# A change to a kernel

A Trainium2 kernel in raw Bass. Each change is traced through the code before it is run; then its result is given, and at the end why.

## The inputs

From the reference program:

~~~python
D_MODEL = 1024
BATCH = 1
SEQ = 256
DEPTH = 1
HEAD_DIM = 64
RWKV_HEADS = 12
RWKV_WIDTH = RWKV_HEADS * HEAD_DIM
DECAY_LORA = 64
ICLR_LORA = 64
GATE_LORA = 128
ATTN_GROUPS = ((128, 1), (512, 4), (2048, 16))
HEADS_PER_GROUP = 4
ATTN_HEADS = HEADS_PER_GROUP * len(ATTN_GROUPS)
ATTN_WIDTH = ATTN_HEADS * HEAD_DIM
ATTN_OUT_WIDTH = HEADS_PER_GROUP * HEAD_DIM
ATTN_BLOCK = 128
ROPE_THETA = 10000.0
D_FF = -(-8 * D_MODEL // (3 * 256)) * 256
SHIFT_WIDTH = 3 * RWKV_WIDTH + DECAY_LORA + ICLR_LORA + GATE_LORA
IN_WIDTH = SHIFT_WIDTH + 3 * ATTN_WIDTH + 2 * D_MODEL
NORM_EPS = 1e-6
GN_EPS = 64e-5
DEPTH_2 = 2
HEAD_DIM_2 = D_MODEL // 16
NSA_HEADS = 8
NSA_KV_GROUPS = 2
FOX_HEADS = 4
MOBA_HEADS = 4
MIX_WIDTH = (NSA_HEADS + FOX_HEADS + MOBA_HEADS) * HEAD_DIM_2
ROPE_DIM = HEAD_DIM_2 // 4
ROPE_THETA_2 = 500000.0
CMP_LEN = 32
CMP_STRIDE = 16
CMP_HIDDEN = 4 * HEAD_DIM_2
SLC_LEN = 64
SLC_TOPN = 8
WIN = 512
MOBA_BLOCK = 256
MOBA_TOPK = 3
QBLOCK = 128
def setup_inputs(seed=0):
    out = dict(first_inputs(seed))
    for name, value in second_inputs(seed + 1).items():
        if name != "x":
            out[name + "_2"] = value
    return out
def setup_inputs(seed=0):
    import zlib
    import numpy as np
    out = dict(_drawn_inputs(seed))
    spreads = {}
    factors = {'g_post_mix': 3.297,
     'w2': 8.0,
     'k_k': 3.583,
     'k_a': 2.856,
     'lnx_w': 4.956,
     'lnx_b': 8.0,
     'g_pre_ffn': 2.757,
     'g_post_ffn': 4.017,
     'norm_g_2': 3.259,
     'b_ada_2': 5.547,
     'fox_fbias_2': 64.0,
     'cmp_pos_2': 6.478}
    for name, (base, spread) in spreads.items():
        noise = np.random.default_rng([zlib.crc32(name.encode()), seed]).standard_normal(out[name].shape)
        drawn = base * np.exp(spread * noise) if base else spread * noise
        out[name] = __import__('jax').numpy.asarray(drawn.astype(out[name].dtype))
    for name, factor in factors.items():
        out[name] = (out[name] * factor).astype(out[name].dtype)
    return out
~~~

## The kernel

This version passes the check below. Parts that the changes do not touch are left out, as marked.

~~~python
import math
from contextlib import ExitStack
import numpy as np
import concourse.bass as bass
from concourse import mybir
F32 = mybir.dt.float32
F32R = mybir.dt.float32r
I32 = mybir.dt.int32
ACT = mybir.ActivationFunctionType
ALU = mybir.AluOpType
AX = mybir.AxisListType
P = 128
D = 1024
S = 256
NT = S // P
# ... lines 16 to 31 left out
CONST_WIDTHS = (
    ("ident", P), ("rope1", P), ("rope2", P), ("swap", P), ("blockones", P), ("ident_stack", HD),
    ("tri", P), ("ones", P), ("causal", S),
# ... lines 35 to 38 left out
PARAM_WIDTHS = (
    ("b_ada1", 48), ("g_norm", 2 * KD), ("g_post", 2 * KD),
    ("final_g", KD), ("mu", SHIFT_TILES), ("w0", 6), ("a0", 6), ("k_k", 6),
# ... lines 42 to 56 left out
def constants():
# ... lines 58 to 80 left out
    put("ones", np.ones((P, P)))
# ... lines 82 to 110 left out
def cols(v):
    return np.asarray(v).reshape(-1, P).T
# ... lines 113 to 117 left out
def rows_chunked(w):
    k, n = w.shape
    return np.ascontiguousarray(w.T.reshape(n // 512, 4, P, k).transpose(0, 2, 1, 3).reshape(n // 512, P, 4 * k))
def layout(inp):
# ... lines 122 to 159 left out
    return {
        "const": const, "params": params, "layers": layers,
        "early": np.concatenate([np.concatenate([g["w2"][0], g["a2"][0]], 0), g["g2"][0], early], 1),
        "x": g["x"][0].reshape(NT, P, D).transpose(1, 0, 2).reshape(P, NT * D),
# ... lines 164 to 197 left out
def build(nc, T, out):
    with ExitStack() as ctx:
# ... lines 200 to 205 left out
        x = sb("x_res", [P, NT, D])
        xn = sb("xn", [P, NT, D])
# ... lines 208 to 220 left out
        stat = sb("stat", [P, 48])
# ... lines 222 to 242 left out
        def K(name, a=0, b=None):
            if name in EARLY_AT:
                at, w = EARLY_AT[name]
                return early[:, at + a:at + (w if b is None else b)]
            at, w = CONST_AT[name]
            return const[:, at + a:at + (w if b is None else b)]
        def PR(name, a=0, b=None):
            at, w = PARAM_AT[name]
            return params[:, at + a:at + (w if b is None else b)]
# ... lines 252 to 266 left out
        v1 = v1.rearrange("p (t n) -> p t n", t=NT)
# ... lines 268 to 307 left out
        v2 = v2.rearrange("p (t n) -> p t n", t=NT)
# ... lines 309 to 317 left out
        ident = K("ident")
        s_params, s_const, s_x, s_lora, s_layers, s_c = (sem(n + "_loaded") for n in ("params", "const", "x", "lora", "layers", "c"))
# ... lines 320 to 344 left out
        c_ready = sem("c_ready")
# ... lines 346 to 475 left out
                           [cm2[:, j * S:(j + 1) * S] for j in range(16)])
        KK_SCALED, KK_SQUARED, KK_SUMMED, KK_CLAMPED, KK_ROOT, KK_INVERTED, KK_DONE = 13, 14, 17, 19, 20, (23, 25, 27), 29
        CM_G, CM_2 = len(T1), len(T1) + len(TG)
        DONE_MIX1, DONE_FFN1, DONE_A, DONE_MIX2, DONE_B, PER_LAYER_DONE = 0, 4, 7, 10, 14, 10
        def split_index(n):
            return n - 1 - (n - 1) // 3
        def since(base, k):
            return base + max(k, 0)
        def behind(base, k):
            return base + k if k > 0 else 0
        UNITS = []
        for t in range(4):
            for branch, ktile, v0 in ((1, 2, 0), (2, 3, 128)):
                for e in range(2):
                    UNITS.append((t, e, 4 + t, ktile, v0 + e * HD, 3 * (t + 4 * e) + branch, None))
        for t in range(2):
            for e in range(2):
                UNITS.append((4 + t, e, 8 + t, 10 + t, 256 + (2 * t + e) * HD, None, 2 * t + e))
        for t in range(2):
            for e in range(2):
                UNITS.append((6 + t, e, 12 + t, 14 + t, 512 + (2 * t + e) * HD, None, None))
        NU = len(UNITS)
        NP = NU // 2
        LAST_OF_PAIR = {u[0]: i // 2 for i, u in enumerate(UNITS)}
        S_BANK, T_BANK, O_BANK = ((2, 3), (0, 1)), (4, 5), (6, 7)
        def half(e):
            return slice(HD * e, HD * e + HD)
        @block.sync
        def _(sp):
            sp.dma_start(params[:], T["params"]).then_inc(s_params, 16)
            released = [None, None]
            def load(g, src, release):
                if released[0]:
                    wait(sp, *released[0])
                n = src.shape[-1]
                sp.dma_start(ring[:, g % 2, 0:n], src).then_inc(slot_full[g % 2], 16)
                released[:] = [released[1], release]
            def ffn_split(g, f, done=None):
                up, dn = 2 * FC * f, FC * f
                def step(c, i=0):
                    sp.wait_ge(up_low, up + 2 * (c - 1) + 2 * i)
                    sp.dma_start(ring[:, (g + c) % 2], T["up"][FC * f + c + i]).then_inc(slot_full[(g + c) % 2], 16)
                    sp.wait_ge(dn_low, dn + c - 1 + i)
                    sp.dma_start(ring_down[:, c % 2], T["down"][FC * f + c + i]).then_inc(down_full[c % 2], 16)
                    if f < ADA_FFNS:
                        m = ADA_PER_FFN * f + c - 2
                        for q in range(4):
                            sp.wait_ge(apart_used, 32 + 4 * (m - 1) + q + 1 + 4 * i)
                            sp.dma_start(ada_slot[:, q], T["ada"][ADA1_CHUNKS - FIRST + m + i, :, q * D:(q + 1) * D]).then_inc(apart_full[q], 16)
                for c in range(2):
                    load(g + c, T["up"][FC * f + c], (up_low, up + 2 * (c + 1)))
                wait(sp, down_done, FC * f)
                if done is not None:
                    sp.wait_ge(bank_full, done)
                for c in range(2):
                    sp.dma_start(ring_down[:, c], T["down"][FC * f + c]).then_inc(down_full[c], 16)
                with sp.Fori(0, FC - 3, 2) as i:
                    step(2, i)
                    step(3, i)
# ... lines 535 to 544 stand in the diff
                load(g + c, T["in1"][c], (cm_full, 4 * (c + 1)) if c < 8 else (tm_full, 2))
# ... lines 546 to 553 stand in the diff
            for c in range(4):
                load(g + c, T["gates1"][c], (cm_full, 32 + 4 * (c + 1)))
            sp.wait_ge(gn_var, 1)
            sp.dma_start(pos_i, T["pos"].broadcast_to([P, S])).then_inc(s_lora, 16)
            sp.dma_start(now[:], T["layers"][0]).then_inc(s_layers, 16)
            load(g + 4, T["w_b"], (ym_full, 8))
            sp.wait_ge(pass_done, PAIRS // 2)
            sp.dma_start(side, T["w_out"][1]).then_inc(side_loaded, 16)
            for c in range(2):
                load(g + 5 + c, T["w_a"][c], (ym_full, 8 + 4 * (c + 1)))
            load(g + 7, T["w_out"][0], (bank_full, 3))
            ffn_split(G_FFN1, 0, DONE_MIX1 + 4)
            for l in range(LAYERS):
                g = G_LAYER + PER_LAYER * l
                ffn_split(g, 1 + 2 * l)
                g += FC
                for c, part in enumerate(IN2_ORDER):
                    a, w = IN2_AT[part], 8 * IN2_WIDTHS[part]
                    used = (cm_full, 48 + 16 * l + 4 * (part + 1)) if part < 4 else (tm_full, 4 + 4 * l + 2 * (part - 3))
                    load(g + c, T["in2"][l, :, a:a + w], used)
                    if c == 1:
                        sp.wait_ge(down_done, FC * (2 + 2 * l))
                        sp.dma_start(side, T["cmp1"][2 * l + 1]).then_inc(side_loaded, 16)
                        sp.wait_ge(apart_used, 32 + 4 * ADA_PER_FFN * (2 * l + 2))
                        sp.dma_start(cmp_side, T["cmp1"][2 * l]).then_inc(cmp_loaded, 16)
                sp.wait_ge(cmp_full, l + 1)
                sp.dma_start(side, T["w_out2"][2 * l + 1]).then_inc(side_loaded, 16)
                load(g + 6, T["w_out2"][2 * l], (bank_full, DONE_MIX2 + PER_LAYER_DONE * l + 3))
                sp.wait_ge(o_ready, 8 * (l + 1))
                sp.dma_start(now[:], T["layers"][l + 1]).then_inc(s_layers, 16)
                ffn_split(g + MIX2_CHUNKS, 2 + 2 * l, DONE_MIX2 + PER_LAYER_DONE * l + 4)
            sp.wait_ge(s_layers, 16 * (LAYERS + 1))
            for t in range(NT):
                sp.wait_ge(y_ready, t + 1)
                sp.dma_start(out[:, t], xn[:, t]).then_inc(s_out, 16)
            sp.wait_ge(s_out, 16 * NT)
        @block.tensor
        def _(pe):
            mm = pe.matmul
            def chunk(g, more=0):
                pe.wait_ge(slot_full[g % 2], full_count(g, more))
                return up_slot(g)
            def transposes(n, t):
                for q in range(2):
                    pe.wait_ge(xn_ready, 3 * n + 1 + (t and 1 + q))
                    for k in range(4 * q, 4 * q + 4):
                        last = pe.transpose(bank[t if q else 6 + t][:, (k % 4) * P:(k % 4 + 1) * P], xn[:, t, k * P:(k + 1) * P], ident)
                    last.then_inc(ht_full, 1)
            def gate_row(n, column, part=range(KD)):
                if part[0] == 0:
                    wait(pe, fin_read, 4 * n)
                for k in part:
                    last = mm(bank[2 + k // 4][:, (k % 4) * P:(k % 4 + 1) * P], column[:, k:k + 1].broadcast_to([P, P]), ident,
                              start=True, stop=True)
                if part[-1] == KD - 1:
                    last.then_inc(row_full, 1)
            def hand_over(n, column, mods, behind_ffn):
                pe.wait_ge(mod_ready, mods)
                if not behind_ffn:
# ... lines 613 to 621 left out
            def ffn_split(f, n):
# ... lines 623 to 660 left out
                def down(c, i=0):
# ... lines 662 to 664 left out
                    for t in range(NT):
# ... lines 666 to 693 left out
            def rotate(table, base, rbase, j):
# ... lines 695 to 699 left out
                mm(bank[6 + r % 2][:, 0:S], K(kind), raw[:, q % 3, 1:S + 1], start=True, stop=True).then_inc(rope_full, 1)
            def channel_major(g, table, base, rbase):
                for j in range(len(table)):
# ... lines 703 to 707 left out
                    if table is T1 and j == KK_SUMMED:
                        pe.wait_ge(sq_ready, 1)
                        for n in range(3):
                            last = mm(bank[n], K("blockones"), norm_kk[:, n * 512:(n + 1) * 512], start=True, stop=True)
# ... lines 712 to 718 left out
            def token_major(g, width, banks):
                w = chunk(g)
                for t in range(NT):
                    token_half(w, width, banks[t], t)
            def project(g, lhs, sides):
                w0 = chunk(g)
                pe.wait_ge(side_loaded, 16 * sides)
                for t in range(NT):
# ... lines 727 to 773 left out
            def rwkv():
# ... lines 775 to 789 left out
                def unit(ps, n):
# ... lines 791 to 802 left out
                    if h == 0:
                        mm(bank[7][:, 0:S], K("blockones"), cs[:, lp], start=True, stop=True)
# ... lines 805 to 927 left out
                for n in range(3):
                    last = mm(bank[n], K("blockones"), ymix[:, n * 512:(n + 1) * 512], start=True, stop=True)
# ... lines 930 to 933 left out
                for n in range(3):
                    last = mm(bank[5 + n], K("blockones"), sq[:, n * 512:(n + 1) * 512], start=True, stop=True)
# ... lines 936 to 958 left out
            def mixer2(l):
# ... lines 960 to 976 left out
                for i in range(2):
                    last = mm(bank[i][:, 0:S], K("swap"), cm2[:, i * S:(i + 1) * S], start=True, stop=True)
# ... lines 979 to 981 left out
                for t in range(NT):
# ... lines 983 to 1009 left out
                mm(bank[2][:, 0:P], lf8[:, 0], K("tri"), start=True, stop=True)
                mm(bank[2][:, P:S], lf8[:, 0], K("ones"), start=True, stop=False, skip_group_check=True)
                mm(bank[2][:, P:S], lf8[:, 1], K("tri"), start=False, stop=True, skip_group_check=True).then_inc(f_full, 1)
# ... lines 1013 to 1019 left out
                for t in range(NT):
# ... lines 1021 to 1027 left out
                def qk(p):
# ... lines 1029 to 1035 left out
                    for qs, ks, at in ((slice(0, P), slice(0, P), 0), (slice(P, S), slice(0, S), P)):
# ... lines 1037 to 1041 left out
                        if both[0][2][6] is not None:
                            for dst, h, u in both:
                                pick = K("fox_row", u[6], u[6] + 1)[h]
                                mm(dst, pick.broadcast_to([HD, P]), f_neg[h, ks], start=False, stop=False, skip_group_check=True)
                            for dst, h, u in both:
                                pick = K("fox_row", u[6], u[6] + 1)[h]
# ... lines 1048 to 1081 left out
                for t in range(NT):
# ... lines 1083 to 1100 left out
                project(g + 6, lambda k, t: o2[:, k * S + t * P:k * S + (t + 1) * P], 2 * l + 3)
            pe.wait_ge(s_const, 16)
            for t in range(NT):
                transposes(0, t)
            wait_ht(0)
            channel_major(G_MIX1, T1, 0, 0)
            pe.wait_ge(kn_clamped, 1)
            token_major(G_MIX1 + 8, 512, (0, 1))
            token_major(G_MIX1 + 9, 256, (2, 3))
            attention1()
            rwkv()
            merge()
            pe.wait_ge(ym_ready, 8)
            pe.wait_ge(row_ready, 1)
            project(G_GATES + 7, lambda k, t: merged[:, k * S + t * P:k * S + (t + 1) * P], 1)
            hand_over(1, mod_gate[:, 1], 2, False)
            ffn_split(0, 1)
            for l in range(LAYERS):
                hand_over(2 + 3 * l, mod_gate[:, 0], 3 + 2 * l, True)
                ffn_split(1 + 2 * l, 2 + 3 * l)
                hand_over(3 + 3 * l, mod_gate[:, 1], 4 + 2 * l, True)
                mixer2(l)
                hand_over(4 + 3 * l, mod_gate[:, 2], 4 + 2 * l, False)
                ffn_split(2 + 2 * l, 4 + 3 * l)
            gate_row(8, PR("final_g"))
        @block.scalar
        def _(act):
            f = F = act.activation
            def to_row(n):
                act.wait_ge(row_full, n + 1)
                f(row[:], psum[:, 2:4, :].rearrange("p b n -> p (b n)"), ACT.Copy).then_inc(row_ready, 1)
            def high_up(f, g, c, h, i=0):
                if h == 0:
                    act.wait_ge(slot_full[(g + c) % 2], full_count(g + c, i))
                wait(act, half_done, 2 * FC * f + 2 * (c - 1) + h + 1 + 2 * i if c else 0)
                F(up_hi[:, h], ring[:, (g + c) % 2, h * 2048:(h + 1) * 2048], ACT.Copy).then_inc(up_high, 1)
            def high_down(f, c, i=0):
                act.wait_ge(down_full[c % 2], 16 * ((6 - c % 2) * f + c // 2 + 1) + 8 * i)
                if c == FC - 1:
                    act.wait_ge(half_done, 2 * FC * f + 2 * c + 2)
                elif c:
                    act.wait_ge(down_done, FC * f + c + i)
                F(up_hi[:, 1] if c == FC - 1 else dn_hi, ring_down[:, c % 2], ACT.Copy).then_inc(dn_high, 1)
            def ffn_split(f, g, following=None):
                def one(c, i=0):
                    if c < FC - 1:
                        high_up(f, g, c + 1, 0, i)
                    elif following is not None:
                        act.wait_ge(half_done, 2 * FC * f + 2 * c + 1)
                        high_up(f + 1, following, 0, 0)
                    act.wait_ge(half_done, 2 * FC * f + 2 * (c + 1) + 2 * i)
                    wait(act, act_ready, FC * f + c + i - 1 if c >= 2 else FC * f)
                    F(silu[:, c % 2], bank[4 + 2 * (c % 2)], ACT.Silu).then_inc(silu_ready, 1)
                    if c < FC - 1:
                        high_up(f, g, c + 1, 1, i)
                    high_down(f, c, i)
                one(0)
                one(1)
                with act.Fori(0, FC - 3, 2) as i:
                    one(2, i)
# ... lines 1161 to 1167 stand in the diff
                            act.wait_ge(s_x, 16)
                        else:
                            act.wait_ge(x_ready, 4 * n - 3 + j)
                        c = slice(j % 2 * 512, (j % 2 + 1) * 512)
                        f(xn[:, t, c], x[:, t, c], ACT.Square, accum_out=stat[:, 20 + j:21 + j]).then_inc(ss_ready, 1)
                    act.wait_ge(ss_ready, 4 * n + 2 * t + 2)
                    act.wait_ge(ms_ready, 2 * n + t + 1)
                    f(stat[:, 4 + t:5 + t], stat[:, 21 + 2 * t:22 + 2 * t], ACT.Sqrt, bias=stat[:, 2 + t:3 + t], scale=1.0 / D).then_inc(sd_ready, 1)
                if not rows:
                    to_row(n)
                    return
                act.wait_ge(mod_ready, mods)
                def modulated(dst, t):
                    for k in range(4):
                        last = f(dst[:, k, t * P:(t + 1) * P], bank[6 + t][:, k * P:(k + 1) * P], ACT.Identity,
                                 bias=mod[:, 24 * sub + k:24 * sub + k + 1], scale=mod_scale[:, sub, k:k + 1])
                    return last
                for t in range(NT):
                    act.wait_ge(ht_full, 4 * n + 2 * t + 1)
                    last = modulated(hT if split_of is None else h_hi, t)
                last.then_inc(ht_act, 1)
                if split_of is not None:
                    high_up(*split_of, 0, 1)
                    for t in range(NT):
                        modulated(hT, t).then_inc(ht_plain, 1)
                if n:
                    to_row(n)
            def channel_major(table, base, qbase, part=range(64)):
                for j, (kind, q, _, dest) in enumerate(table):
                    if j not in part:
                        continue
                    act.wait_ge(cm_full, base + j + 1)
                    if q is not None:
                        wait(act, cm_out, since(qbase, q - 2))
                        dest = raw[:, q % 3, 1:S + 1]
                    f(dest, bank[4 + j % 2][:, 0:S], ACT.Sigmoid if kind == "sigmoid" else ACT.Copy).then_inc(cm_evac, 1)
                    if table is T1 and j == KK_ROOT:
                        act.wait_ge(kn_clamped, 1)
                        f(norm_kk, norm_kk, ACT.Sqrt).then_inc(kn_sqrt, 1)
            def rms_of_output(n, done, downs=None):
                f(stat[:, 31:32], K("ones", 0, 1), ACT.Sqrt)
                for t in range(NT):
                    for j in (2 * t, 2 * t + 1):
                        if j == 3 and downs is not None:
                            act.wait_ge(down_done, downs)
                        else:
                            act.wait_ge(bank_full, done + j + 1)
                        f(xn_flat[:, j * 512:(j + 1) * 512], bank[j], ACT.Square, accum_out=stat[:, 8 + j:9 + j]).then_inc(fss_ready, 1)
                    act.wait_ge(fss_ready, 4 * n + 2 * t + 2)
                    act.wait_ge(fms_ready, 2 * n + t + 1)
                    f(stat[:, 14 + t:15 + t], stat[:, 9 + 2 * t:10 + 2 * t], ACT.Sqrt, bias=stat[:, 12 + t:13 + t], scale=1.0 / D).then_inc(fsd_ready, 1)
            def early_gate(j):
                act.wait_ge(cm_full, CM_G + j + 1)
                f(gate_raw[j], bank[3 if j == 1 else 0][:, 0:S], ACT.Copy).then_inc(cm_evac, 1)
            def attention1():
                def exps(i):
                    act.wait_ge(s1_max, i + 1)
                    c = 2 * (i % 2)
                    for q, (a, b) in enumerate(((0, P), (P, 384))):
# ... lines 1227 to 1241 left out
            def rwkv():
# ... lines 1243 to 1246 left out
                def low_rank(w):
# ... lines 1248 to 1250 left out
                    f(sgw[:, c], b0[:, 0:S], ACT.Sigmoid, bias=PR("w0", w, w + 1))
                    f(iclr[:, c], b1[:, 0:S], ACT.Sigmoid, bias=PR("a0", w, w + 1))
# ... lines 1253 to 1296 left out
                    if beside:
                        turned(ps + 1, 2)
                        turned(ps + 1, 3)
                    for step, z in ((0, 0), (1, 128)):
                        act.wait_ge(m_full, 2 * ps + step + 1)
                        f(state[:, :, step + 1], bank[1 - step][:, z:z + 128].rearrange("p (w n) -> p w n", w=2), ACT.Copy).then_inc(m_ready, 1)
                    act.wait_ge(yc_full, ps + 1)
                    f(ymix[:, ps * 512:(ps + 1) * 512].rearrange("p (w r n) -> p r w n", r=2, n=C),
                      psum[:, 2:4, 0:S].rearrange("p r (w n) -> p r w n", n=C), ACT.Copy).then_inc(pass_done, 1)
                for j in range(8):
                    f(sig[:, j * S:(j + 1) * S], gate_raw[j], ACT.Sigmoid)
                channel_major(TG, CM_G, 0, (8,))
                act.wait_ge(gn_ms, 1)
                f(sq, sq, ACT.Sqrt).then_inc(gn_sd, 1)
            def mixer2(l):
                base, qbase, U = CM_2 + 16 * l, Q1 + Q2 * l, NP * l
                channel_major(T2, base, qbase, range(0, 4))
                for i, (c0, c1) in enumerate(((0, 512), (512, 796))):
                    for t in range(NT):
                        act.wait_ge(tm_full, 4 + 4 * l + 2 * i + t + 1)
                        f(v2[:, t, c0:c1], bank[4 + 2 * i + t][:, 0:c1 - c0], ACT.Copy).then_inc(tm_ready, 1)
                act.wait_ge(tm_ready, 8 + 4 * l)
                f(g2sig, v2[:, :, 768:792], ACT.Exp, scale=-1.0).then_inc(gate_exp, 1)
                act.wait_ge(fx_neg, l + 1)
                f(ftmp[:, 16:24], ftmp[:, 8:16], ACT.Exp).then_inc(fx_exp, 1)
                act.wait_ge(fx_exp, l + 1)
                f(ftmp[:, 24:32], ftmp[:, 16:24], ACT.Ln, bias=1.0).then_inc(fx_ln, 1)
                act.wait_ge(cmp_full, l + 1)
                f(gt, bank[2][:, 0:P], ACT.Gelu_apprx_tanh).then_inc(gelu_ready, 1)
                channel_major(T2, base, qbase, range(4, 11))
                act.wait_ge(cs_sub, l + 1)
                f(csm, csm, ACT.Exp, scale=SCALE).then_inc(cs_exp, 1)
                def exps(i):
                    act.wait_ge(s_max, U + i + 1)
                    c = 4 * (i % 3)
                    for e in range(2):
                        for q, (a, b) in enumerate(((0, P), (P, 384))):
                            part = pb[:, (2 * i + e) % 6, a:b]
                            last = f(part, part, ACT.Exp, bias=nb[:, c + 2 * e + q:c + 2 * e + q + 1], scale=SCALE, accum_out=rs[:, c + 2 * e + q:c + 2 * e + q + 1])
                    last.then_inc(p_raw, 1)
                channel_major(T2, base, qbase, range(11, 13))
                exps(0)
                channel_major(T2, base, qbase, (13,))
                act.wait_ge(cst_full, l + 1)
                f(cpt, bank[0][:, 0:S], ACT.Copy).then_inc(cpt_ready, 1)
                channel_major(T2, base, qbase, (14,))
                exps(1)
                channel_major(T2, base, qbase, (15,))
                for i in range(2, NP + 4):
                    if i < NP:
                        exps(i)
                    if 2 <= i < NP + 2:
                        p = i - 2
                        act.wait_ge(t_full, 2 * (U + p) + 2)
                        wait(act, pv_full, behind(U, p - 1))
                        f(pt[:, (2 * p + 1) % 4], bank[T_BANK[1]][:, 0:384], ACT.Copy).then_inc(t_ready[1], 1)
                    for pair, p in LAST_OF_PAIR.items():
                        if p + 4 == i:
                            act.wait_ge(pv_full, U + p + 1)
# ... lines 1356 to 1362 stand in the diff
            for i in range(4):
                act.wait_ge(tm_full, i + 1)
                a, b = ((0, 512), (512, 768))[i // 2]
                f(v1[:, i % 2, a:b], bank[i][:, 0:b - a], ACT.Copy).then_inc(tm_ready, 1)
            act.wait_ge(s_c, 32)
            f(c2_row[:], c2_row[:], ACT.Silu).then_inc(c_ready, 1)
            attention1()
            rwkv()
            act.wait_ge(cm_evac, CM_G + 9)
            to_row(0)
            channel_major(TG, CM_G, 0, range(9, 16))
            act.wait_ge(ang_ready, 1)
            f(sin2[:], sin2[:], ACT.Sin)
            f(cos2[:], cos2[:], ACT.Sin).then_inc(trig_ready, 1)
            act.wait_ge(ym_full, 16)
            high_up(0, G_FFN1, 0, 0)
            rms_of_output(0, DONE_MIX1)
            norm(1, 1, 2, split_of=(0, G_FFN1))
            ffn_split(0, G_FFN1, G_LAYER)
            rms_of_output(1, DONE_FFN1, FC)
            for l in range(LAYERS):
                G_A = G_LAYER + PER_LAYER * l
                norm(2 + 3 * l, 0, 3 + 2 * l, split_of=(1 + 2 * l, G_A))
                ffn_split(1 + 2 * l, G_A)
                norm(3 + 3 * l, 1, 4 + 2 * l)
                mixer2(l)
                G_B = G_A + FC + MIX2_CHUNKS
                high_up(2 + 2 * l, G_B, 0, 0)
                norm(4 + 3 * l, 2, 4 + 2 * l, split_of=(2 + 2 * l, G_B))
                ffn_split(2 + 2 * l, G_B, G_LAYER + PER_LAYER * (l + 1) if l < LAYERS - 1 else None)
            norm(8, 0, rows=False)
        @block.vector
        def _(dve):
            v = Steps(dve, dve_step)
            tt, ts, stt = dve.tensor_tensor, dve.tensor_scalar, dve.scalar_tensor_tensor
            mod3 = mod[:].rearrange("p (s j k) -> p s j k", s=3, j=3)
            def angles():
                turn_hi = 6.28125
                turn_lo = 2 * math.pi - turn_hi
                magic = 1.5 * 2.0 ** 23
                dve.wait_ge(s_lora, 32)
                dve.wait_ge(cm_evac, CM_G + 9)
                m = turns
                v(dve.tensor_copy(posf, pos_i))
                v.settle()
                v(ts(ang, posf, K("inv_freq2"), None, ALU.mult))
                v.settle()
                for dst, quarter in ((sin2, 0.0), (cos2, 0.25)):
                    v(ts(m, ang, 1 / (2 * math.pi), quarter, ALU.mult, ALU.add))
                    v.settle()
                    v(ts(m, m, magic, None, ALU.add))
                    v.settle()
                    v(ts(m, m, magic, None, ALU.subtract))
                    v.settle()
                    v(stt(posf, m, -turn_hi, ang, ALU.mult, ALU.add))
                    v.settle()
                    v(stt(posf, m, -turn_lo, posf, ALU.mult, ALU.add))
                    v.settle()
                    v(ts(posf, posf, quarter * 2 * math.pi, None, ALU.add))
# ... lines 1422 to 1481 left out
            def mean_square(n, t):
                dve.wait_ge(ss_ready, 4 * n + 2 * t + 1)
                ts(stat[:, 2 + t:3 + t], stat[:, 20 + 2 * t:21 + 2 * t], 1.0 / D, EPS, ALU.mult, ALU.add).then_inc(ms_ready, 1)
            def normed(n, t):
                dve.wait_ge(sd_ready, 2 * n + t + 1)
                v(dve.reciprocal(stat[:, 6 + t:7 + t], stat[:, 4 + t:5 + t]))
                v.settle()
                for c in ((slice(0, 512), slice(512, D)) if t else (slice(0, D),)):
                    ts(xn[:, t, c], x[:, t, c], stat[:, 6 + t:7 + t], None, ALU.mult).then_inc(xn_ready, 1)
            def modulate(n, sub, split):
# ... lines 1492 to 1496 left out
                for t in range(NT):
# ... lines 1498 to 1500 left out
                if split:
                    modulated(hT, 0)
                    v(modulated(hT, 1))
                    for t in range(NT):
# ... lines 1505 to 1507 left out
            def quarter(n, j, done, rms, downs=None):
# ... lines 1509 to 1515 left out
                if rms:
                    last = stt(fin[:, j % 2], bank[j], stat[:, 16 + j // 2:17 + j // 2], r, ALU.mult, ALU.mult)
# ... lines 1518 to 1525 left out
            def output_rms(n, t):
                dve.wait_ge(fss_ready, 4 * n + 2 * t + 1)
                ts(stat[:, 12 + t:13 + t], stat[:, 8 + 2 * t:9 + 2 * t], 1.0 / D, EPS, ALU.mult, ALU.add).then_inc(fms_ready, 1)
                dve.wait_ge(fsd_ready, 2 * n + t + 1)
                v(dve.reciprocal(stat[:, 16 + t:17 + t], stat[:, 14 + t:15 + t]))
                v.settle()
            def hand_over(n, done, rms, sub, split, downs=None):
# ... lines 1533 to 1540 left out
                mean_square(n + 1, 0)
                if downs is None:
                    normed(n + 1, 0)
                quarter(n, 3, done, rms, downs)
                if downs is not None:
                    normed(n + 1, 0)
                mean_square(n + 1, 1)
                if sub is None:
                    return
                normed(n + 1, 1)
                modulate(n + 1, sub, split)
            def kk_norms(j):
                if j == KK_SCALED:
                    dve.wait_ge(cm_out, 12)
                    for w in range(PAIRS):
                        last = ts(kk[:, w * S:(w + 1) * S], k_t[:, w * S:(w + 1) * S], PR("k_k", w, w + 1), None, ALU.mult)
# ... lines 1557 to 1564 left out
            def channel_major(table, base, qbase, rbase, part=range(64)):
                for j, (kind, q, r, dest) in enumerate(table):
                    if j not in part:
                        continue
                    if kind == "shift":
                        dve.wait_ge(cm_pre, q + 1)
                        stt(dest, pre[:, q % 3], PR("mu", j, j + 1), raw[:, q % 3, 1:S + 1], ALU.mult, ALU.add).then_inc(cm_out, 1)
                    elif r is not None:
                        sin = K("sin1") if kind == "rope1" else sin2[:]
# ... lines 1574 to 1586 left out
            def attention1():
                def maxima(i):
# ... lines 1589 to 1591 left out
                    for g in range(3):
                        for q, (a, b) in enumerate(((0, P), (P, 384))):
                            v(masked_max(p1[:, i % 2, g, a:b], bank[4 + g][:, a:b], K("dilated", 384 * g + a, 384 * g + b),
# ... lines 1595 to 1611 left out
            def rwkv():
                col = lambda a, w: a[:, w * S:(w + 1) * S]
                by_chunk = lambda a: a.rearrange("p (c n) -> p c n", c=4)
                def scans(ps, lp):
                    w = 2 * ps + lp
                    dve.wait_ge(lr_ready, w + 1)
                    for c in range(4):
                        last = dve.tensor_tensor_scan(cs[:, lp, c * C:(c + 1) * C], K("ones", 0, C), sgw[:, w * S + c * C:w * S + (c + 1) * C],
                                                      0.0, ALU.mult, ALU.add)
                    last.then_inc(cs_ready, 1)
                def keys(ps, lp):
                    w = 2 * ps + lp
                    v(ts(kbuf[:, lp], col(iclr, w), PR("k_a", w, w + 1), PR("k_a", w, w + 1), ALU.mult, ALU.subtract))
# ... lines 1625 to 1633 left out
                def products(ps, lp):
                    w, decay = 2 * ps + lp, decays[ps % 2]
                    v(stt(cs[:, lp], col(r_t, w), PR("r_k", w, w + 1), kbuf[:, lp], ALU.mult, ALU.mult))
                    v.settle()
                    tt(by_chunk(kbuf[:, lp]), by_chunk(kt[:, lp]), decay[:, lp, :, C:C + 1].broadcast_to([P, 4, C]), ALU.mult).then_inc(dve_prep, 1)
                def masked(ps, n):
# ... lines 1640 to 1642 left out
                    v(tt(scores[:, pair].rearrange("p e k n -> p e (k n)"), psum[:, 4:6, 0:5 * C], K("score_mask").unsqueeze(1).broadcast_to([P, 2, 5 * C]),
# ... lines 1644 to 1647 left out
                    tt(xys[ps % 2][:, lp, 0, 2 * h:2 * h + 2], scores[:, pair, 4], K("ident_stack").unsqueeze(1).broadcast_to([P, 2, C]),
# ... lines 1649 to 1662 left out
                for ps in range(PAIRS // 2):
# ... lines 1664 to 1692 left out
                    for step, b, t in ((0, bank[1], 128), (1, bank[0], 256)):
                        for lp in range(2):
                            last = stt(trans[:, lp, step], K("ident_stack"), decay[:, lp, step + 1, C:C + 1], b[:, t + lp * HD:t + (lp + 1) * HD],
# ... lines 1696 to 1713 left out
                for w in range(PAIRS):
                    v(ts(col(dev, w), col(dev, w), PR("lnx_w", w, w + 1), PR("lnx_b", w, w + 1), ALU.mult, ALU.add))
# ... lines 1716 to 1745 left out
            def mixer2(l):
# ... lines 1747 to 1794 left out
                tt(vblk, bank[3][:, 64:128].unsqueeze(1).broadcast_to([P, 8, HD]), K("cmp_block").unsqueeze(2).broadcast_to([P, 8, HD]),
# ... lines 1796 to 1798 left out
                ts(f_neg, bank[2][:, 0:S], -1.0, None, ALU.mult).then_inc(f_ready, 1)
                channel_major(T2, base, qbase, rbase, range(5, 8))
                dve.wait_ge(cs_full, l + 1)
                csm4 = csm.rearrange("p (t h c) -> p t h c", t=2, h=8)
                for e in range(2):
                    v(tt(csm4[:, :, 4 * e:4 * e + 4], bank[e][:, 0:128].rearrange("p (t h c) -> p t h c", t=2, h=4),
                         K("cmp_add").rearrange("p (t c) -> p t c", t=2).unsqueeze(2).broadcast_to([P, 2, 4, 16]), ALU.add))
                v.settle()
                csm3 = csm.rearrange("p (h c) -> p h c", c=16)
                v(dve.tensor_reduce(cst[:, 0:16], csm3, AX.X, ALU.max))
                v.settle()
                tt(csm3, csm3, cst[:, 0:16].unsqueeze(2).broadcast_to([P, 16, 16]), ALU.subtract).then_inc(cs_sub, 1)
                dve.wait_ge(cs_exp, l + 1)
                v(tt(csm4, csm4, K("cmp_keep").rearrange("p (t c) -> p t c", t=2).unsqueeze(2).broadcast_to([P, 2, 8, 16]), ALU.mult))
                v.settle()
                v(dve.tensor_reduce(cst[:, 16:32], csm3, AX.X, ALU.add))
                v.settle()
                v(ts(cst[:, 16:32], cst[:, 16:32], 1e-30, None, ALU.max))
                v.settle()
                v(dve.reciprocal(cst[:, 32:48], cst[:, 16:32]))
                v.settle()
                v(tt(cst[:, 48:64].rearrange("p (t h) -> p t h", t=2), cst[:, 32:48].rearrange("p (t h) -> p t h", t=2), g2sig[:, :, 0:24:3], ALU.mult))
                v.settle()
                tt(csm3, csm3, cst[:, 48:64].unsqueeze(2).broadcast_to([P, 16, 16]), ALU.mult).then_inc(cs_prob, 1)
                def maxima(i):
                    dve.wait_ge(s_full, U + i + 1)
                    wait(dve, t_full, 2 * behind(U, i - 2))
                    dve.memset(mx[:, 16:17], 0.0)
                    c = 4 * (i % 3)
                    for e in range(2):
                        b = bank[S_BANK[i % 2][e]]
                        v(masked_max(pb[:, (2 * i + e) % 6, 0:P], b[:, 0:P], K("causal", P, S), mx[:, c + 2 * e:c + 2 * e + 1]))
                        v(masked_max(pb[:, (2 * i + e) % 6, P:384], b[:, P:384], K("causal"), mx[:, c + 2 * e + 1:c + 2 * e + 2]))
                    v.settle()
                    ts(nb[:, c:c + 4], mx[:, c:c + 4], -SCALE, None, ALU.mult).then_inc(s_max, 1)
                def scales(i):
                    c = 4 * (i % 3)
                    gate = UNITS[2 * i][5]
                    dve.wait_ge(p_raw, U + i + 1)
                    if gate is None:
                        dve.reciprocal(ri[:, c:c + 4], rs[:, c:c + 4]).then_inc(r_scale, 1)
                    else:
                        v(dve.reciprocal(ri[:, 12 + c:16 + c], rs[:, c:c + 4]))
                        v.settle()
                        tt(ri[:, c:c + 4].rearrange("p (e t) -> p e t", e=2), ri[:, 12 + c:16 + c].rearrange("p (e t) -> p e t", e=2),
                           g2sig[:, :, gate:gate + 13:12].rearrange("p t e -> p e t"), ALU.mult).then_inc(r_scale, 1)
                maxima(0)
                channel_major(T2, base, qbase, rbase, (12,))
                scales(0)
                channel_major(T2, base, qbase, rbase, (13,))
                maxima(1)
                channel_major(T2, base, qbase, rbase, (14, 15))
                for i in range(2, NP + 2):
                    if i < NP:
                        maxima(i)
                    if i < NP + 1:
                        scales(i - 1)
                    p = i - 2
                    dve.wait_ge(t_full, 2 * (U + p) + 1)
# ... lines 1858 to 1869 stand in the diff
            v.settle()
            stt(mod_scale[:, 0], mod3[:, 0, 1], 1.0, PR("g_norm", 0, KD), ALU.add, ALU.mult).then_inc(mod_ready, 1)
            dve.wait_ge(mod_ready, 1)
            modulate(0, 0, False)
            channel_major(T1, 0, 0, 0)
            for j in range(28, 32):
                ada_beside(j)
            dve.wait_ge(apart_used, 4 * 8)
            v(tt(mod[:, 16:48], mod_raw[:, 0, 16:48], PR("b_ada1", 16, 48), ALU.add))
            v.settle()
            v(stt(mod_scale[:, 1], mod3[:, 1, 1], 1.0, PR("g_norm", KD, 2 * KD), ALU.add, ALU.mult))
            tt(mod_gate[:, 0:2], mod3[:, 0:2, 2], PR("g_post").rearrange("p (s k) -> p s k", s=2), ALU.mult).then_inc(mod_ready, 1)
            attention1()
            rwkv()
            angles()
            merge()
            low_up(0, G_FFN1, 0, 0)
            hand_over(0, DONE_MIX1, True, 1, True)
            dve.wait_ge(c_ready, 2)
            ffn_split(0, G_FFN1, 1, lambda: mod_first(0), G_LAYER)
            hand_over(1, DONE_FFN1, True, 0, True, FC)
            for l in range(LAYERS):
                G_A = G_LAYER + PER_LAYER * l
                G_B = G_A + FC + MIX2_CHUNKS
                ffn_split(1 + 2 * l, G_A, 2 + 3 * l, lambda: mod_rest(l))
                hand_over(2 + 3 * l, DONE_A + PER_LAYER_DONE * l, False, 1, False, FC * (2 + 2 * l))
                mixer2(l)
                low_up(2 + 2 * l, G_B, 0, 0)
                hand_over(3 + 3 * l, DONE_MIX2 + PER_LAYER_DONE * l, False, 2, True)
                if l < LAYERS - 1:
                    ffn_split(2 + 2 * l, G_B, 4 + 3 * l, lambda: mod_first(l + 1), G_A + PER_LAYER)
                    hand_over(4 + 3 * l, DONE_B + PER_LAYER_DONE * l, False, 0, True, FC * (3 + 2 * l))
                else:
                    ffn_split(2 + 2 * l, G_B, 4 + 3 * l, None)
                    hand_over(4 + 3 * l, DONE_B + PER_LAYER_DONE * l, False, None, False, FC * (3 + 2 * l))
            dve.wait_ge(row_ready, 9)
            for t in range(NT):
                dve.wait_ge(sd_ready, 16 + t + 1)
                v(dve.reciprocal(stat[:, 6 + t:7 + t], stat[:, 4 + t:5 + t]))
                v.settle()
                stt(xn[:, t], x[:, t], stat[:, 6 + t:7 + t], row[:], ALU.mult, ALU.mult).then_inc(y_ready, 1)
        @block.gpsimd
        def _(pool):
            g = Steps(pool, pool_step)
            tt, ts = pool.tensor_tensor, pool.tensor_scalar
            def channel_major(table, base, qbase, part=range(64)):
                for j, (kind, q, _, _) in enumerate(table):
                    if q is None or j not in part:
                        continue
                    pool.wait_ge(cm_evac, base + j + 1)
                    wait(pool, cm_out, since(qbase, q - 2))
                    if kind == "shift":
                        tt(pre[:, q % 3], raw[:, q % 3, 0:S], raw[:, q % 3, 1:S + 1], ALU.subtract).then_inc(cm_pre, 1)
                    else:
                        if kind == "rope2":
                            pool.wait_ge(trig_ready, 1)
                        cos = K("cos1") if kind == "rope1" else cos2[:]
                        tt(pre[:, q % 3], raw[:, q % 3, 1:S + 1], cos, ALU.mult).then_inc(cm_pre, 1)
                    if table is T1 and j == KK_SQUARED:
# ... lines 1929 to 1933 left out
            def add(n):
                for t in range(NT):
# ... lines 1936 to 1944 left out
            def rwkv():
# ... lines 1946 to 1965 left out
                def first_y(ps, n):
                    y = xys[ps % 2][:, n // 2, 1, 2 * (n % 2):2 * (n % 2) + 2]
                    pool.wait_ge(sc_ready, 4 * ps + n + 1)
                    g(tt(y, scores_of[ps % 2][:, 2 * n:2 * n + 2, 0], K("level1_t").unsqueeze(1).broadcast_to([P, 2, C]), ALU.mult))
                    g.settle()
                    tt(y, y, K("ident_stack").unsqueeze(1).broadcast_to([P, 2, C]), ALU.add)
                def next_n(ps, j, lp):
                    n, four = ps * len(LEVELS) + j, slice(4 * lp, 4 * lp + 4)
                    wait(pool, w_full, 2 * n + lp - 3)
                    tt(inv_ns[n % 2][:, four], scores_of[ps % 2][:, four, 0], K("levels_t", j * C, (j + 1) * C).unsqueeze(1).broadcast_to([P, 4, C]),
# ... lines 1976 to 2014 left out
            pool.wait_ge(s_const, 16)
# ... lines 2016 to 2040 left out
def program(nc, arrays):
    T = {n: nc.dram_tensor(f"in_{n}", a.shape, mybir.dt.from_np(a.dtype), kind="ExternalInput").ap() for n, a in arrays.items()}
    out = nc.dram_tensor("out_0", (P, NT, D), F32, kind="ExternalOutput").ap()
    build(nc, T, out)
def kernel(**inputs):
# ... lines 2046 to 2051 left out
    return r.results[0]["out_0"].reshape(P, NT, D).transpose(1, 0, 2).reshape(1, NT * P, D)
~~~

## The check

Each version is built for the chip and then run in the instruction-level simulator with its race detector on. The run must end, and the outputs must be finite and agree with the reference within bounds. A version can fail by a data race, a semaphore race, a deadlock, NaN or inf, wrong values, a read of memory that it has not written, or a refusal by the build. The simulator fills memory that was never written with NaN and refuses most reads of bytes that still belong to an earlier tile.

## Change 1, to the kernel above

~~~diff
--- before.py
+++ after.py
@@ -535,10 +535,10 @@
                 step(FC - 1)
                 released[:] = [(up_low, up + 2 * (FC - 1)), (up_low, up + 2 * FC)]
             sp.dma_start(c_row, T["c"].broadcast_to([P, D])).then_inc(s_c, 16)
+            sp.dma_start(x[:], T["x"].rearrange("p (t n) -> p t n", t=NT)).then_inc(s_x, 16)
             for b in range(len(HEAD) - 1):
                 sp.dma_start(ada_head[:, HEAD[b]:HEAD[b + 1]].rearrange("p b n -> p (b n)"), T["ada_head"][:, HEAD[b] * D:HEAD[b + 1] * D]).then_inc(head_full[b], 16)
-                if b == 3:
-                    sp.dma_start(x[:], T["x"].rearrange("p (t n) -> p t n", t=NT)).then_inc(s_x, 16)
+                if b == 4:
                     sp.dma_start(const[:], T["const"]).then_inc(s_const, 16)
             g = G_MIX1
             for c in range(9):
@@ -546,8 +546,9 @@
                 for s in range(4 if c else 0):
                     wait(sp, apart_used, 4 * (c - 1) + s - 3)
                     sp.dma_start(ada_tile[:, s], T["ada"][c - 1, :, s * D:(s + 1) * D]).then_inc(apart_full[s], 16)
-                if c == 2:
+                if c == 1:
                     sp.dma_start(early[:, 0:EARLY_N], T["early"]).then_inc(s_lora, 16)
+                    sp.wait_ge(c_ready, 1)
                     sp.dma_start(c2_row[:], T["c_2"].broadcast_to([P, D])).then_inc(s_c, 16)
             load(g + 9, T["in1_v"], (tm_full, 4))
             g = G_GATES
@@ -1161,7 +1162,7 @@
                     one(3, i)
                 one(FC - 1)
             def norm(n, sub, mods=None, rows=True, split_of=None):
-                f(stat[:, 30:31], K("ones", 0, 1), ACT.Sqrt)
+                f(stat[:, 30:31], K("ones", 0, 1) if n else PR("mu", 0, 1), ACT.Sqrt)
                 for t in range(NT):
                     for j in (2 * t, 2 * t + 1):
                         if n == 0:
@@ -1356,7 +1357,7 @@
                             f(o2[:, pair * S:(pair + 1) * S], bank[O_BANK[pair % 2]][:, 0:S], ACT.Copy).then_inc(o_ready, 1)
             act.wait_ge(s_c, 16)
             f(c_row, c_row, ACT.Silu).then_inc(c_ready, 1)
-            act.wait_ge(s_const, 16)
+            act.wait_ge(s_params, 16)
             norm(0, 0, 1)
             act.wait_ge(pool_zero, 1)
             channel_major(T1, 0, 0)
@@ -1858,12 +1859,11 @@
                     wait(dve, pv_full, behind(U, p - 1))
                     dve.tensor_copy(pt[:, (2 * p) % 4], bank[T_BANK[0]][:, 0:384]).then_inc(t_ready[0], 1)
             dve.wait_ge(c_ready, 1)
+            for t in range(NT):
+                mean_square(0, t)
+                normed(0, t)
             for j in range(4 * FIRST):
                 ada_first(j)
-                if j in (10, 12):
-                    mean_square(0, j == 12)
-                if j in (11, 13):
-                    normed(0, j == 13)
             dve.wait_ge(s_params, 16)
             dve.wait_ge(ada_used, FIRST)
             v(tt(mod[:, 0:16], mod_raw[:, 0, 0:16], PR("b_ada1", 0, 16), ALU.add))
~~~

### Trace

1. The hunks in order.
- Sync, head: the `x` DMA (`s_x`) moves before the `ada_head` loop, and the `const` DMA (`s_const`) moves from `b == 3` to `b == 4`.
- Sync, in1 loop: `early` (`s_lora`) and `c2_row` (`s_c`) move from `c == 2` to `c == 1`, with `sp.wait_ge(c_ready, 1)` between them.
- Scalar `norm`: the Sqrt input for `n == 0` becomes `PR("mu", 0, 1)`, writing `stat[:, 30:31]`.
- Scalar start: the wait on `s_const` becomes a wait on `s_params`.
- Vector start: `mean_square(0, t)` and `normed(0, t)` move ahead of all `ada_first(j)`. They touch `stat`, `x`, `xn`, `ms_ready` and `xn_ready`.

2. The `x` DMA. `x = sb("x_res", [P, NT, D])` is its own buffer, and the old DMA had no wait before it either. Readers: Scalar executes `act.wait_ge(s_x, 16)` before each square for n = 0. Vector reads `x` in `normed` after `sd_ready`, which Scalar raises after its `s_x` wait. `s_x` still receives one increment of 16, so both readers are ordered.

3. The `const` DMA at `b == 4`. Is there a trip 4? `range(len(HEAD) - 1)` must exceed 4, and HEAD is left out. `mod[:, 0:16]` is filled from `mod_raw[:, 0, 0:16]` after `4 * FIRST` calls of `ada_first`, which fits FIRST = 4 and 16 tiles. The old test `b == 3` shows only that at least four pieces were expected. With exactly four, `s_const` would stay at 0 and Tensor would hang at `pe.wait_ge(s_const, 16)`. No printed line shows that case; the point stays a residual risk.

4. Who leaned on the removed Scalar wait for `s_const`? `norm(0, ...)` read `K("ones", 0, 1)` and now reads params. Later Scalar reads of const, such as `K("ones", 0, 1)` in `rms_of_output` and in `norm` with n = 1, come long after `act.wait_ge(ht_full, ...)` and `cm_full`. Tensor increments those after its own `pe.wait_ge(s_const, 16)`, so the chain DMA, `s_const`, Tensor, `ht_full`, Scalar orders them. The identity matrix in the transposes is read by Tensor after the same wait. The Pool queue has its own `pool.wait_ge(s_const, 16)`.

5. Vector and const. The moved pair uses only `stat`, `x` and immediates. The following `dve.wait_ge(s_params, 16)` covers `b_ada1` and `g_norm`. Const reads such as `K("sin1")` sit in `channel_major`, whose inputs come from Tensor by way of `cm_full`, Scalar and Pool. The body of `ada_first` is left out; the old code ran j = 0 to 10 before any Vector wait on something Scalar produced after `s_const`, so a const read in those trips would already have been unordered.

6. `PR("mu", 0, 1)` with Sqrt. It is a [P,1] fp32 view in SBUF, legal for ScalarE, and `s_params` at 16 precedes it. Params is one DMA, so its completion at 16 means all bytes landed. Could mu be negative and give NaN? The distribution of mu is left out; `factors` does not scale it and `spreads` is empty. It is a token-shift mix, used as `stt(dest, pre, mu, raw, mult, add)`, for which values in 0 to 1 are usual. The result goes to `stat[:, 30:31]`, and the printed uses of `stat` touch columns 2 to 9, 12 to 17, 20 to 23 and 31, so column 30 feeds no result. The instruction is a table warm-up. A negative mu is still a small risk.

7. Vector's new order. For t = 0, `mean_square` waits `ss_ready >= 1`. Scalar gives that after `s_c` 16, `s_params` 16 and `s_x` 16, from DMAs that Sync issues with no wait. Scalar then waits `ss_ready >= 2` and `ms_ready >= 1` and raises `sd_ready` to 1; Vector's `normed(0, 0)` continues. For t = 1 the values are `ss_ready >= 3`, then 4, `ms_ready` 2, `sd_ready` 2. Scalar next waits `mod_ready >= 1`, which Vector reaches after `ada_first`. Nothing here needs Vector's later work, so there is no cycle.

8. `xn_ready` counts. `normed(0, 0)` increments once and `normed(0, 1)` twice, total 3. Tensor waits 1 for t = 0, then 2 and 3 for t = 1. These match. The reciprocal is followed by `v.settle()`, so the same-engine read of `stat[:, 6 + t]` is guarded, as the Trainium skill (VectorE: DVE Perf Modes) requires a semaphore for such a read.

9. Is `xn` now overwritten by `ada_first`, or does it share bytes with `ada_head`? Scalar's squares write all of `xn[:, t, c]` for n = 0. In the old code nothing ordered them against `ada_first(0)` to `ada_first(9)`: of Scalar's increments Vector waited only for `c_ready`, and Scalar only for `s_c`, `s_const` and `s_x`. Either sharing would have been a race before. The old `normed` for t = 0 also had to survive the later calls. Since those squares cover both halves, the moved `normed` writes are safe for t = 1 too.

10. `c2_row` and `s_c`. The first increment takes `s_c` to 16, Scalar waits 16 and then raises `c_ready` to 1. Sync now waits `c_ready >= 1` before issuing the second DMA, so the second increment cannot meet the wait for 16. Without this, sixteen partial increments of two DMAs could mix, which the Trainium skill (DMA: Bandwidth & Descriptors) warns of. Scalar later waits 32. The second `c_ready` increment follows that wait, so Sync's wait for 1 has a single source. `c_ready` itself comes from Scalar without help from Sync beyond already issued DMAs, so no deadlock.

11. Does `c2_row` or `early` overlay live bytes? Formerly `load(g + 2)` first waited `cm_full >= 4`, which implies transposes, `mod_ready` 1 and all `ada_first` done. Now trip c = 1 has `load` with `released[0]` None and `wait(sp, apart_used, s - 3)` with values -3 to 0, so `early` is issued with no such order. If `early` or `c2_row` shared bytes with `ada_head`, this would be a race. The allocations are left out. `c2_row[:]` is indexed as a whole tensor, whereas `c_row` is used as a view.

12. `c_row` in particular: `apart_full` tiles continue through j = 31 in `ada_beside`, whose product presumably takes silu(c) from `c_row`; that lies after the old positions of both DMAs, so an overlay of `c_row` would already have failed. For `ada_head`, no printed line shows an overlay by either target; it remains the main exposure.

13. `s_lora`. One increment of 16 from `early`, the second from `pos_i` after `gn_var`. The order of the two is unchanged, and `dve.wait_ge(s_lora, 32)` still needs both. An earlier `early` only helps its readers.

14. Weighing. Counts, table input, const coverage and deadlock checks close. The open points are the length of HEAD, the home of `early` relative to `ada_head`, and the sign of mu. The riskiest new access is the unguarded `early` DMA, for which no closing line is printed; the riskiest one that closes is the second `s_c` increment, by `sp.wait_ge(c_ready, 1)`. The printed lines show no fault, so a pass is expected; a race on `early` would be the likeliest failure.

Verdict before the run: it passes the check (chance of passing: 75 in 100).

### Result

The version passed the check. It also gave the right result on a Trainium2 chip.

## Why change 1 passed

A near version failed with a semaphore race:

~~~text
SemaphoreRace: SP (I-69) increments semaphore 105:c_loaded from 16 to 32 and is not ordered after Activation (I-7831)'s wait for it >= 16, which can be met by SP (I-53) (incremented it to 16) and also by this update: on hardware the wait may pass after either.
~~~

From that version to this one:

~~~diff
--- before.py
+++ after.py
@@ -549,4 +549,5 @@
                 if c == 1:
                     sp.dma_start(early[:, 0:EARLY_N], T["early"]).then_inc(s_lora, 16)
+                    sp.wait_ge(c_ready, 1)
                     sp.dma_start(c2_row[:], T["c_2"].broadcast_to([P, D])).then_inc(s_c, 16)
             load(g + 9, T["in1_v"], (tm_full, 4))
~~~

The easiest place to break was the earlier `c2_row` DMA. Both it and the `c_row` DMA add 16 to `s_c`, and Scalar starts with `act.wait_ge(s_c, 16)`.

The near version has the same lines except `sp.wait_ge(c_ready, 1)`. Its message names SP I-53 and SP I-69, the two increments, and Activation I-7831, whose wait for 16 either could meet. In trip `c == 1`, `load` has no release to wait for and the `apart_used` targets are only -3 to 0, so no printed line held I-69 back until Scalar had passed its wait or until the `c_row` DMA's increment had completed.

The deciding rule comes from the message and the Trainium skill on DMA: an increment of 16 is gathered from several engines, so two DMAs in flight can fill one count together. Scalar could then read `c_row` before it had fully landed.

In this version Scalar raises `c_ready` only after its wait and its Silu, and SP issues the second DMA only after `c_ready` is 1. In the kernel before the change the DMA stood in trip `c == 2`, whose `load` waits for `cm_full` 4. That count needs Scalar's norm output, hence its earlier wait for `s_c`.

The new wait closes no cycle, because the `c` and `params` DMAs are already issued. The run and the chip result agree.

The trace in hindsight. The forecast was right. Step 10 decided it: it tied `sp.wait_ge(c_ready, 1)` to the mixing of two DMAs' increments, which the near version's message confirms.

Step 6 is false in "columns 2 to 9, 12 to 17, 20 to 23 and 31": `stat[:, 8 + j:9 + j]` with j from 0 to 3 also uses 10 and 11, so the first range is 2 to 17. Column 30 stays unused by results.

Step 9 is false for t = 1. In the old code Scalar's squares for t = 1 came after its wait for `ms_ready` 1, which Vector raised only after `ada_first(10)`, so only the t = 0 squares were unordered against `ada_first(0)` to `ada_first(9)`. The old order therefore gave no evidence that the t = 1 half of `xn` could be written that early; the pass shows it.

Steps 3, 5, 11 and 12 rested on left-out lines, and step 6 guessed the range of mu. The pass settles that `s_const` is raised, that `early` meets no race here, and that the mu input does no harm on the tested data.

To carry over. When a DMA moves earlier and shares a semaphore with another DMA, check that, before the second is issued, either the waiter of the first count has provably passed or the increments it counts have completed, including waits that its old position supplied indirectly.
